# A change to a kernel

A Trainium2 kernel in raw Bass. Each change is traced through the code before it is run; then its result is given, and at the end why.

## The inputs

From the reference program:

~~~python
D_MODEL = 1024
BATCH = 1
SEQ = 1024
DEPTH = 2
N_MIXERS = 2
ROPE_THETA = 500000.0
NORM_EPS = 1e-6
Q_BLOCK = 128
MLA_HEADS = 16
MLA_Q_LORA = 384
MLA_KV_LORA = 256
MLA_NOPE = 64
MLA_ROPE = 32
MLA_V = 64
MLA_QK = MLA_NOPE + MLA_ROPE
MLA_DOWN = MLA_Q_LORA + MLA_KV_LORA + MLA_ROPE
DIFF_HEADS = 8
DIFF_HEAD_DIM = 64
DIFF_V = 2 * DIFF_HEAD_DIM
DIFF_ROPE = DIFF_HEAD_DIM // 4
DIFF_QK_WIDTH = DIFF_HEADS * 2 * DIFF_HEAD_DIM
DIFF_V_WIDTH = DIFF_HEADS * DIFF_V
DIFF_QKV = 2 * DIFF_QK_WIDTH + DIFF_V_WIDTH
D_FF = 2816
CONV_WIDTH = 3
N_MLA_LAYERS = (DEPTH + N_MIXERS - 1) // N_MIXERS
N_DIFF_LAYERS = DEPTH // N_MIXERS
kernel_name = 'hybrid_mla_diffattn_convffn_encoder'
_drawn_inputs = setup_inputs
def setup_inputs(seed: int = 0) -> dict:
    key = jax.random.key(seed)
    ks = jax.random.split(key, 24)
    f32 = jnp.float32
    def dense(k, lead, fan_in, fan_out):
        return jax.random.normal(k, lead + (fan_in, fan_out), f32) * fan_in ** -0.5
    def gain(k, shape):
        return 1.0 + 0.02 * jax.random.normal(k, shape, f32)
    na, nb = (N_MLA_LAYERS,), (N_DIFF_LAYERS,)
    return {
        'x': jax.random.normal(ks[0], (BATCH, SEQ, D_MODEL), f32),
        'positions': jnp.broadcast_to(jnp.arange(SEQ, dtype=jnp.int32), (BATCH, SEQ)),
        'attn_norm_g': gain(ks[1], (DEPTH, D_MODEL)),
        'ffn_norm_g': gain(ks[2], (DEPTH, D_MODEL)),
        'final_norm_g': gain(ks[3], (D_MODEL,)),
        'mla_w_down': dense(ks[4], na, D_MODEL, MLA_DOWN),
        'mla_q_norm_g': gain(ks[5], na + (MLA_Q_LORA,)),
        'mla_kv_norm_g': gain(ks[6], na + (MLA_KV_LORA,)),
        'mla_w_uq': dense(ks[7], na, MLA_Q_LORA, MLA_HEADS * MLA_QK),
        'mla_w_ukv': dense(ks[8], na, MLA_KV_LORA, MLA_HEADS * (MLA_NOPE + MLA_V)),
        'mla_w_o': dense(ks[9], na, MLA_HEADS * MLA_V, D_MODEL),
        'diff_w_qkv': dense(ks[10], nb, D_MODEL, DIFF_QKV),
        'diff_lam_q1': 0.1 * jax.random.normal(ks[11], nb + (DIFF_HEAD_DIM,), f32),
        'diff_lam_k1': 0.1 * jax.random.normal(ks[12], nb + (DIFF_HEAD_DIM,), f32),
        'diff_lam_q2': 0.1 * jax.random.normal(ks[13], nb + (DIFF_HEAD_DIM,), f32),
        'diff_lam_k2': 0.1 * jax.random.normal(ks[14], nb + (DIFF_HEAD_DIM,), f32),
        'diff_w_o': dense(ks[15], nb, DIFF_V_WIDTH, D_MODEL),
        'ffn_w_up': dense(ks[16], (DEPTH,), D_MODEL, 2 * D_FF),
        'ffn_conv_w': jax.random.normal(ks[17], (DEPTH, CONV_WIDTH, 2 * D_FF), f32) * CONV_WIDTH ** -0.5,
        'ffn_conv_b': 0.02 * jax.random.normal(ks[18], (DEPTH, 2 * D_FF), f32),
        'ffn_w_down': dense(ks[19], (DEPTH,), D_FF, D_MODEL),
    }
def setup_inputs(seed=0):
    import zlib
    import numpy as np
    out = dict(_drawn_inputs(seed))
    spreads = {}
    factors = {'final_norm_g': 26.928,
     'mla_q_norm_g': 8.0,
     'mla_kv_norm_g': 8.0,
     'diff_lam_k2': 146.992,
     'ffn_norm_g': 8.0,
     'diff_lam_q1': 14.074,
     'diff_lam_k1': 38.126,
     'diff_lam_q2': 25.392,
     'ffn_conv_b': 8.0,
     'diff_w_qkv': 3.197,
     'diff_w_o': 3.214}
    for name, (base, spread) in spreads.items():
        noise = np.random.default_rng([zlib.crc32(name.encode()), seed]).standard_normal(out[name].shape)
        drawn = base * np.exp(spread * noise) if base else spread * noise
        out[name] = __import__('jax').numpy.asarray(drawn.astype(out[name].dtype))
    for name, factor in factors.items():
        out[name] = (out[name] * factor).astype(out[name].dtype)
    return out
~~~

## The kernel

This version passes the check below. Parts that the changes do not touch are left out, as marked.

~~~python
import math
from contextlib import ExitStack
import numpy as np
import concourse.bass as bass
from concourse import mybir
F32 = mybir.dt.float32
F32R = mybir.dt.float32r
I32 = mybir.dt.int32
ACT = mybir.ActivationFunctionType
ALU = mybir.AluOpType
AX_X = mybir.AxisListType.X
P = 128
D_MODEL = 1024
SEQ = 1024
HALF = 512
KT = D_MODEL // P
QT = SEQ // P
NORM_EPS = 1e-6
ROPE_THETA = 500000.0
MLA_HEADS, MLA_NOPE, MLA_ROPE, MLA_V = 16, 64, 32, 64
MLA_QK = MLA_NOPE + MLA_ROPE
MLA_Q_LORA, MLA_KV_LORA = 384, 256
CQ, CKV = MLA_Q_LORA // P, MLA_KV_LORA // P
MLA_UNITS = CQ + CKV + 1
MLA_SCALE = MLA_QK ** -0.5
DIFF_HEADS, DIFF_DIM = 8, 64
# ... lines 27 to 29 left out
DIFF_LAYER = 1
# ... lines 31 to 34 left out
V_ATTN_G, V_FFN_G, V_FINAL_G = 0, 2 * KT, 4 * KT
V_CQ_G = 5 * KT
V_CKV_G = V_CQ_G + CQ
V_CONV_W = V_CKV_G + CKV
V_CONV_B = V_CONV_W + 2 * 3 * 2 * FT
V_COLS = V_CONV_B + 2 * 2 * FT
C_IDENT, C_PAIR, C_ROPE = 0, P, 2 * P
C_COLS = C_ROPE + 12
# ... lines 43 to 51 left out
def need(eng, sem, count):
    if isinstance(count, int) and count <= 0:
        return
    eng.wait_ge(sem, count)
def flat(ap):
    return ap.rearrange("p a n -> p (a n)")
class Norm:
    def __init__(self, sem, tag, n, width, x, gain, hi, lo, sq, scaled, stat, psum_sum, psum_rstd,
                 per_tile=False, x_ready=None):
        self.n, self.width, self.x, self.gain, self.hi, self.lo = n, width, x, gain, hi, lo
# ... lines 62 to 132 stand in the diff
        self.loaded, self.hi_done, self.lo_done = sem(tag + "_loaded"), sem(tag + "_hi_done"), sem(tag + "_lo_done")
        self.used, self.count = used or sem(tag + "_used"), count
def load_weight(eng, w, n, source):
    need(eng, w.hi_done, n)
    need(eng, w.lo_done, n)
    eng.dma_start(w.raw[:], source).then_inc(w.loaded, 16)
def split_high(act, w, n, used=None):
    act.wait_ge(w.loaded, 16 * (n + 1))
    if not (isinstance(n, int) and n == 0):
        act.wait_ge(w.used, w.count(n) if used is None else used)
    act.activation(w.hi[:], w.raw[:], ACT.Copy).then_inc(w.hi_done, 1)
def split_low(pool, w, n):
    pool.wait_ge(w.hi_done, n + 1)
    pool.tensor_tensor(w.lo[:], w.raw[:], w.hi[:].bitcast(F32), ALU.subtract).then_inc(w.lo_done, 1)
# ... lines 147 to 153 left out
class Rope:
    def __init__(self, sem, tag, space):
        self.pos, self.whole = space[0].bitcast(I32), space[1].bitcast(I32)
        self.ang, self.k, self.k_hi, self.k_lo = space[2:6]
        self.chain, self.ready, self.table_done = sem(tag + "_chain"), sem(tag + "_ready"), sem(tag + "_table_done")
        self.base = 0
def rope_dve(dve, r, col, pos_ready, cst):
    c = [0]
    def step(ins):
        c[0] += 1
        ins.then_inc(r.chain, 1)
        dve.wait_ge(r.chain, r.base + c[0])
    freq, turn = cst[:, col:col + 1], cst[:, col + 1:col + 2]
    pos_ready(dve)
    step(dve.tensor_copy(r.ang, r.pos))
    step(dve.tensor_scalar(r.ang, r.ang, freq, None, ALU.mult))
    step(dve.tensor_scalar(r.whole, r.ang, 1.0 / _TWO_PI, turn, ALU.mult, ALU.add))
    step(dve.tensor_copy(r.k, r.whole))
    step(dve.tensor_scalar(r.whole, r.k, 1.0 / 4096.0, None, ALU.mult))
    step(dve.tensor_copy(r.k_hi, r.whole))
    step(dve.tensor_scalar(r.k_hi, r.k_hi, 4096.0, None, ALU.mult))
    step(dve.tensor_tensor(r.k_lo, r.k, r.k_hi, ALU.subtract))
    for part in (PI_1, PI_2, PI_3):
        for k in (r.k_hi, r.k_lo):
            step(dve.scalar_tensor_tensor(r.ang, k, -part, r.ang, ALU.mult, ALU.add))
    step(dve.scalar_tensor_tensor(r.ang, r.k, -PI_4, r.ang, ALU.mult, ALU.add))
    step(dve.tensor_scalar(r.ang, r.ang, cst[:, col + 2:col + 3], PI_SAFE, ALU.add, ALU.min))
    dve.tensor_scalar(r.ang, r.ang, -PI_SAFE, None, ALU.max).then_inc(r.ready, 1)
    r.base += c[0]
# ... lines 183 to 190 stand in the diff
        def sem(name):
            return nc.alloc_semaphore(name=tag + name)
        o_raw = sb("o_raw", [P, KT, SEQ], F32)
        slots = [WeightSlot(sem, sb, f"w{s}", [P, KT, P]) for s in range(2)]
        x_loaded = sem("x_loaded")
        o_loaded = [sem(f"o_loaded{k}") for k in range(KT)]
# ... lines 197 to 207 stand in the diff
            stat = sb("stat", [P, QT * KT], F32)
            total = c.enter_context(nc.psum_tensor(tag + "total", [P, HALF], F32))
            nm = Norm(sem, "n", KT, DIFF_V, lambda k: o_raw[:, k, :], lambda k: 1.0 - LAM_INIT,
                           lambda k: hh[:, k, :], lambda k: hl[:, k, :], [s[:] for s in sq],
                           [s[:] for s in scaled], stat, total[:, 0:QT * KT], [a[:] for a in acc],
                           per_tile=True, x_ready=lambda e, k: e.wait_ge(o_loaded[k], 16))
        block = c.enter_context(nc.Block())
        @block.sync
        def _(sp):
            for s in range(2):
                load_weight(sp, slots[s], 0, w_dram[s])
# ... lines 219 to 234 stand in the diff
                split_high(act, slots[s], 0)
            if normed:
                norm_act(act, nm)
# ... lines 238 to 247 stand in the diff
        @block.gpsimd
        def _(pool):
            for s in range(2):
                split_low(pool, slots[s], 0)
            if normed:
# ... lines 253 to 256 left out
        @block.vector
        def _(dve):
# ... lines 259 to 268 stand in the diff
                dve.wait_ge(slots[s].used, i + 1)
# ... lines 270 to 279 stand in the diff
                    add(i, s)
        @block.tensor
# ... lines 282 to 288 stand in the diff
                if not first:
                    pe.wait_ge(out_added, 2 * i + s - 1)
# ... lines 291 to 301 stand in the diff
            for s in range(2):
                unit(0, s, True)
# ... lines 304 to 306 left out
def ffn_phase(nc, layer, x, hh, hl, up_dram, down_dram, vecs, cst, ones):
    tag = f"ffn{layer}_"
    with ExitStack() as c:
        def sb(name, shape, dt):
            return c.enter_context(nc.sbuf_tensor(tag + name, shape, dt))
        def sem(name):
            return nc.alloc_semaphore(name=tag + name)
# ... lines 314 to 322 left out
        stat = sb("stat", [P, QT], F32)
        pre = [c.enter_context(nc.psum_tensor(f"{tag}pre{s}", [P, SEQ], F32)) for s in range(2)]
        acc = [c.enter_context(nc.psum_tensor(f"{tag}acc{s}", [P, HALF], F32)) for s in range(4)]
        NACC = len(acc)
# ... lines 327 to 331 left out
        nm = Norm(sem, "n", KT, D_MODEL, lambda k: x[:, k, :],
                       lambda k: vecs[:, V_FFN_G + KT * layer + k:V_FFN_G + KT * layer + k + 1],
                       lambda k: hh[:, k, :], lambda k: hl[:, k, :],
                       [conv[0][0][:], conv[0][1][:]],
                       [y[0][:], y[1][:], conv[1][0][:], conv[1][1][:]], stat, acc[0][:, 0:QT], [pre[1][:]])
# ... lines 337 to 408 left out
        def _(dve):
# ... lines 410 to 417 left out
            def step(g, parity, first, last):
                for j in range(2):
                    pair = 2 * g + j
                    for s in range(2):
                        cv = conv[s][j]
                        dve.wait_ge(centre_done[s], pair + 1)
                        dve.scalar_tensor_tensor(cv[:, 1:SEQ], pre[s][:, 0:SEQ - 1],
                                                 vec(V_CONV_W + 2 * FT * 3 * layer, s, pair),
                                                 cv[:, 1:SEQ], ALU.mult, ALU.add).then_inc(left_done[s], 1)
                        dve.wait_ge(left_done[s], pair + 1)
                        dve.scalar_tensor_tensor(cv[:, 0:SEQ - 1], pre[s][:, 1:SEQ],
                                                 vec(V_CONV_W + 2 * FT * (3 * layer + 2), s, pair),
                                                 cv[:, 0:SEQ - 1], ALU.mult, ALU.add).then_inc(conv_done[s], 1)
# ... lines 431 to 434 left out
                    dve.tensor_tensor(y[j][:], conv[0][j][:], conv[1][j][:], ALU.mult).then_inc(y_done, 1)
# ... lines 436 to 440 left out
        def _(pe):
            norm_pe(pe, nm, ones, cst[:, C_IDENT:C_IDENT + P])
            def project_down(g, parity):
# ... lines 444 to 446 left out
                for m in range(KT):
                    for half in range(2):
# ... lines 449 to 451 left out
                        for z in range(2):
                            mm = three_passes(pe, acc[n % NACC][:], down[z].hi[:, m, :], down[z].lo[:, m, :],
                                              y_hi[parity][z][:, cols], y_lo[parity][z][:, cols],
                                              z == 0, z == 1)
                        mm.then_inc(acc_ready, 1)
            def step(g, parity, first, last):
                for j in range(2):
                    pair = 2 * g + j
                    for s in range(2):
                        wait_weight(pe, up[s], pair)
# ... lines 462 to 473 stand in the diff
                if not first:
                    project_down(g - 1, 1 - parity)
            groups(pe, step)
            project_down(GROUPS - 1, (GROUPS - 1) % 2)
class Latent:
    def __init__(self, sb):
        self.c_hi = sb("lat_c_hi", [P, CQ + CKV, SEQ], F32R)
# ... lines 481 to 487 stand in the diff
            return c.enter_context(nc.sbuf_tensor(tag + name, shape, dt))
        def sem(name):
            return nc.alloc_semaphore(name=tag + name)
        def psum(name, cols):
            return c.enter_context(nc.psum_tensor(tag + name, [P, cols], F32))
        slots = [WeightSlot(sem, sb, f"w{s}", [P, KT, P]) for s in range(2)]
        raw = sb("raw", [P, CQ + CKV, SEQ], F32)
        space = [x[:, k, :] for k in range(KT)]
        r = Rope(sem, "rope", space)
# ... lines 497 to 503 stand in the diff
        total, spare = psum("total", HALF), psum("spare", HALF)
        rstd = psum("rstd", SEQ)
        nm = Norm(sem, "mn", KT, D_MODEL, lambda k: x[:, k, :],
                       lambda k: vecs[:, V_ATTN_G + k:V_ATTN_G + k + 1],
# ... lines 508 to 522 stand in the diff
            for k in range(KT):
# ... lines 524 to 533 stand in the diff
            for s in range(2):
                split_high(act, slots[s], 0)
            rope_act(act, r, 0, C_ROPE, cst, table[:])
            for m in range(MLA_UNITS - 1):
                act.wait_ge(slots[m % 2].used, m // 2 + 1)
# ... lines 539 to 572 stand in the diff
            norm_pe(pe, nm, ones, ident)
            for m in range(MLA_UNITS):
                w = slots[m % 2]
                wait_weight(pe, w, m // 2)
                need(pe, unit_taken, m - 1)
# ... lines 578 to 597 stand in the diff
    HT = QT
    with ExitStack() as c:
        def sb(name, shape, dt):
            return c.enter_context(nc.sbuf_tensor(tag + name, shape, dt))
        def sem(name):
            return nc.alloc_semaphore(name=tag + name)
        def psum(name, cols):
            return c.enter_context(nc.psum_tensor(tag + name, [P, cols], F32))
        proj_ready = sem("proj_ready")
        w = WeightSlot(sem, sb, "w", [P, CQ + CKV, P], proj_ready, lambda n: 5 * n - 1)
# ... lines 608 to 825 left out
        def _(pe):
# ... lines 827 to 846 left out
            def slot(h, parity, t, n, first, scores, more):
                if scores:
# ... lines 849 to 860 left out
                    mm.then_inc(scores_ready, 1)
                if not (first and t < LAG_T) and (scores or t < LAG_T):
                    m, tm = n - LAG_T, (t - LAG_T) % HT
                    pe.wait_ge(probs_scaled, m + 1)
                    for half in range(2):
# ... lines 866 to 870 left out
                        mm.then_inc(turned, 1)
                if t % 2 == 1 and not (first and t < LAG_V):
# ... lines 873 to 883 left out
                    mm.then_inc(o_ready, 1)
# ... lines 885 to 890 left out
            def head(h, parity, first, last):
                for t in range(HT):
                    slot(h, parity, t, HT * h + t, first, True, not last)
# ... lines 894 to 896 left out
                give_kv(0, half)
# ... lines 898 to 904 stand in the diff
        lat = Latent(sb)
        table = sb("lat_table", [P, SEQ], F32)
        with ExitStack() as d:
# ... lines 908 to 914 stand in the diff
    LAG_V = 5
    HT = QT
    with ExitStack() as c:
        def sb(name, shape, dt):
            return c.enter_context(nc.sbuf_tensor(tag + name, shape, dt))
        def sem(name):
            return nc.alloc_semaphore(name=tag + name)
        def psum(name, cols):
            return c.enter_context(nc.psum_tensor(tag + name, [P, cols], F32))
# ... lines 924 to 940 left out
        passed, through = sb("passed", [P, 1], F32), sb("through", [P, 1], F32)
        lam = sb("lam", [P, 4, DIFF_DIM], F32)
        lam_prod, lam_dot, neg_lam = sb("lam_prod", [P, 2, DIFF_DIM], F32), sb("lam_dot", [P, 2], F32), sb("neg_lam", [P, 1], F32)
        stat = sb("stat", [P, QT], F32)
# ... lines 945 to 958 left out
        gain = V_ATTN_G + KT * DIFF_LAYER
        nm = Norm(sem, "n", KT, D_MODEL, lambda k: x[:, k, :],
                       lambda k: vecs[:, gain + k:gain + k + 1],
                       lambda k: hh[:, k, :], lambda k: hl[:, k, :], [v32[:], o_out[:]],
                       [p[:] for p in p0 + p1], stat, o_ps[:, 0:QT], [s_ps[1][:]])
        K0, K1, Q0, V0, V1, Q1, TURN0, TURN1 = range(8)
# ... lines 965 to 972 left out
        ROT = {K0: 0, K1: 1, Q0: 2, Q1: 3}
# ... lines 974 to 1181 left out
        def _(dve):
# ... lines 1183 to 1212 left out
            def slot(h, parity, t, n, first, scores, more):
# ... lines 1214 to 1220 left out
                if scores:
# ... lines 1222 to 1233 left out
                    dve.reciprocal(inv_sum[:, col:col + 2], row_sum[:, col:col + 2]).then_inc(inv_ready, 1)
                if turn:
                    for half in range(2):
                        dve.wait_ge(pt_hi_done, 2 * n + (half - 1))
                        part = (slice(None), slice(4 * half, 4 * half + 4), slice((tm % 2) * P, (tm % 2 + 1) * P))
                        dve.tensor_tensor(pt_lo[(tm // 2) % 2][part], turn_ps[half][:].rearrange("p (k m) -> p k m", m=P),
                                          pt_hi[(tm // 2) % 2][part].bitcast(F32), ALU.subtract).then_inc(pt_lo_done, 1)
# ... lines 1241 to 1252 left out
            dve.tensor_tensor(lam_prod[:], lam[:, 0:4:2, :], lam[:, 1:4:2, :], ALU.mult).then_inc(lam_step, 1)
# ... lines 1254 to 1262 left out
            dve.scalar_tensor_tensor(neg_lam[:], lam_dot[:, 1:2], -LAM_INIT, lam_dot[:, 0:1], ALU.add,
                                     ALU.subtract).then_inc(lam_step, 1)
# ... lines 1265 to 1267 left out
        def _(pe):
            def project(h, use, w, content):
                half = use in SECOND
                cols = slice(half * HALF, (half + 1) * HALF)
# ... lines 1272 to 1279 stand in the diff
            def turn_v(h, use):
                pe.wait_ge(proj_taken, bank(h, use))
                for k in range(4):
                    k0 = (4 * (use - TURN0) + k) * P
                    mm = pe.transpose(proj_ps[:, k * P:(k + 1) * P], v32[:, k0:k0 + P],
                                      cst[:, C_IDENT:C_IDENT + P])
                mm.then_inc(proj_ready, 1)
            def values(h, t):
# ... lines 1288 to 1292 left out
                for k in range(QT):
                    mm = three_passes(pe, o_ps[:, 0:2 * P], v_hi[:, k, :], v_lo[:, k, :],
                                      pt_hi[b][:, k, :], pt_lo[b][:, k, :], k == 0, k == QT - 1)
                mm.then_inc(o_ready, 1)
            def slot(h, parity, t, n, first, scores, more):
                if scores:
# ... lines 1299 to 1303 left out
                    for m in range(2):
# ... lines 1305 to 1311 left out
                        mm.then_inc(scores_ready, 1)
# ... lines 1313 to 1316 left out
                if not (first and t == 0) and (scores or t == 0):
                    pe.wait_ge(mixed, n)
                    for half in range(2):
# ... lines 1320 to 1324 left out
                        mm.then_inc(turned, 1)
# ... lines 1326 to 1345 left out
def final_norm_phase(nc, x, out_dram, vecs, cst, ones):
    tag = "fin_"
    with ExitStack() as c:
        def sb(name, shape, dt):
            return c.enter_context(nc.sbuf_tensor(tag + name, shape, dt))
        def sem(name):
            return nc.alloc_semaphore(name=tag + name)
        sq = [sb(f"sq{i}", [P, SEQ], F32) for i in range(2)]
        stat = sb("stat", [P, QT], F32)
        total = c.enter_context(nc.psum_tensor(tag + "total", [P, HALF], F32))
        rstd = c.enter_context(nc.psum_tensor(tag + "rstd", [P, SEQ], F32))
        staging = sb("staging", [P, KT, SEQ], F32)
        stored = sem("stored")
        nm = Norm(sem, "n", KT, D_MODEL, lambda k: x[:, k, :],
                       lambda k: vecs[:, V_FINAL_G + k:V_FINAL_G + k + 1], None, None,
                       [s[:] for s in sq], [staging[:, k, :] for k in range(KT)], stat,
                       total[:, 0:QT], [rstd[:]])
        block = c.enter_context(nc.Block())
# ... lines 1364 to 1370 stand in the diff
        def _(act):
            norm_act(act, nm)
        @block.vector
        def _(dve):
            norm_dve(dve, nm)
        @block.tensor
        def _(pe):
            norm_pe(pe, nm, ones, cst[:, C_IDENT:C_IDENT + P])
def encoder_trunk(nc, x, pos, vecs_in, consts_in, mla_down, mla_heads, mla_o, up0, down0, diff_qkv,
                  lam, diff_o, up1, down1, out):
    attn_dram = nc.dram_tensor("head_outputs", (KT, P, SEQ), F32, kind="Internal").ap()
    diff_dram = nc.dram_tensor("diff_outputs", (KT, P, SEQ), F32, kind="Internal").ap()
    x_spill = nc.dram_tensor("x_spill", (P, KT, SEQ), F32, kind="Internal").ap()
    table_dram = nc.dram_tensor("rope_tables", (2, P, SEQ), F32, kind="Internal").ap()
    with ExitStack() as c:
        def sb(name, shape, dt):
            return c.enter_context(nc.sbuf_tensor(name, shape, dt))
        vecs, cst, ones = sb("vecs", [P, V_COLS], F32), sb("cst", [P, C_COLS], F32), sb("ones", [P, 1], F32)
        loaded = c.enter_context(nc.semaphore("small_loaded"))
        ones_set = c.enter_context(nc.semaphore("ones_set"))
        with nc.Block() as block:
            @block.sync
            def _(sp):
                sp.dma_start(vecs[:], vecs_in).then_inc(loaded, 16)
                sp.dma_start(cst[:], consts_in).then_inc(loaded, 16)
                sp.wait_ge(loaded, 32)
            @block.vector
            def _(dve):
# ... lines 1399 to 1409 stand in the diff
        project_phase(nc, "do_", xs, hh, hl, diff_o, vecs, cst, ones, diff_dram, x_spill, True)
        ffn_phase(nc, 1, xs, hh, hl, up1, down1, vecs, cst, ones)
        final_norm_phase(nc, xs, out, vecs, cst, ones)
# ... lines 1413 to 1420 left out
def pack_mla(w_down, w_uq, w_ukv):
    rope = MLA_Q_LORA + MLA_KV_LORA + np.arange(MLA_ROPE)
# ... lines 1423 to 1436 left out
    tables = c[:, C_ROPE:].reshape(P, 3, 4)
# ... lines 1438 to 1441 left out
    half = MLA_ROPE // 2
# ... lines 1443 to 1446 left out
    half = DIFF_ROPE // 2
# ... lines 1448 to 1476 left out
        "mla_down": down, "mla_heads": heads, "mla_o": pack_tiles(w["mla_w_o"][0]),
# ... lines 1478 to 1491 left out
~~~

## The check

Each version is built for the chip and then run in the instruction-level simulator with its race detector on. The run must end, and the outputs must be finite and agree with the reference within bounds. A version can fail by a data race, a semaphore race, a deadlock, NaN or inf, wrong values, a read of memory that it has not written, or a refusal by the build. The simulator fills memory that was never written with NaN and refuses most reads of bytes that still belong to an earlier tile.

## Change 1, to the kernel above

~~~diff
--- before.py
+++ after.py
@@ -62,71 +62,141 @@
         self.sq, self.scaled, self.stat = sq, scaled, stat
         self.psum_sum, self.psum_rstd = psum_sum, psum_rstd
         self.per_tile, self.x_ready = per_tile, x_ready
-        self.cols = QT * (n if per_tile else 1)
+        self.steps = [(k, h) for k in range(n) for h in range(2)] if per_tile else \
+                     [(k, h) for h in range(2) for k in range(n)]
         self.sq_ready, self.sq_summed = sem(tag + "_sq_ready"), sem(tag + "_sq_summed")
         self.mean_ready, self.root_ready = sem(tag + "_mean_ready"), sem(tag + "_root_ready")
         self.rstd_ready, self.spread = sem(tag + "_rstd_ready"), sem(tag + "_rstd_spread")
         self.scaled_ready, self.hi_ready = sem(tag + "_scaled_ready"), sem(tag + "_hi_ready")
         self.lo_even, self.lo_odd = sem(tag + "_lo_even"), sem(tag + "_lo_odd")
-def norm_act(act, nm):
-    for k in range(nm.n):
-        if nm.x_ready:
-            nm.x_ready(act, k)
-        need(act, nm.sq_summed, k - 1)
-        act.activation(nm.sq[k % 2], nm.x(k), ACT.Square).then_inc(nm.sq_ready, 1)
-    act.wait_ge(nm.mean_ready, 1)
-    act.activation(nm.stat[:, 0:nm.cols], nm.stat[:, 0:nm.cols], ACT.Sqrt).then_inc(nm.root_ready, 1)
-    if nm.hi is None:
+    def step_no(self, k, half):
+        return self.steps.index((k, half))
+    def lo_count(self, k, half):
+        done = self.steps[:self.step_no(k, half) + 1]
+        return sum(1 for q, _ in done if q % 2 == k % 2)
+    def scaled_part(self, k, half):
+        return self.scaled[k % len(self.scaled)][:, half * HALF:(half + 1) * HALF]
+    def stat_cols(self, k):
+        return self.stat[:, QT * k:QT * (k + 1)] if self.per_tile else self.stat[:, 0:QT]
+    def sum_cols(self, k):
+        return self.psum_sum[:, QT * k:QT * (k + 1)] if self.per_tile else self.psum_sum[:, 0:QT]
+def norm_square(act, nm, k):
+    if nm.x_ready:
+        nm.x_ready(act, k)
+    need(act, nm.sq_summed, k - len(nm.sq) + 1)
+    act.activation(nm.sq[k % len(nm.sq)], nm.x(k), ACT.Square).then_inc(nm.sq_ready, 1)
+def norm_root(act, nm, k=0):
+    act.wait_ge(nm.mean_ready, k + 1)
+    act.activation(nm.stat_cols(k), nm.stat_cols(k), ACT.Sqrt).then_inc(nm.root_ready, 1)
+def norm_high(act, nm, k, half):
+    i = nm.step_no(k, half)
+    act.wait_ge(nm.scaled_ready, i + 1)
+    act.activation(nm.hi(k)[:, half * HALF:(half + 1) * HALF], nm.scaled_part(k, half),
+                   ACT.Copy).then_inc(nm.hi_ready, 1)
+def norm_act(act, nm, squares=True):
+    if nm.per_tile:
+        for k in range(nm.n + 2):
+            if k < nm.n:
+                norm_square(act, nm, k)
+            if 1 <= k <= nm.n:
+                norm_root(act, nm, k - 1)
+            if k >= 2:
+                for half in range(2):
+                    norm_high(act, nm, k - 2, half)
         return
-    for k in range(nm.n):
-        act.wait_ge(nm.scaled_ready, k + 1)
-        act.activation(nm.hi(k), nm.scaled[k % len(nm.scaled)], ACT.Copy).then_inc(nm.hi_ready, 1)
-def norm_low(eng, nm, k, done):
-    eng.wait_ge(nm.hi_ready, k + 1)
-    eng.tensor_tensor(nm.lo(k), nm.scaled[k % len(nm.scaled)], nm.hi(k).bitcast(F32), ALU.subtract).then_inc(done, 1)
-def norm_dve(dve, nm):
-    dve.wait_ge(nm.sq_summed, nm.n)
-    dve.tensor_scalar(nm.stat[:, 0:nm.cols], nm.psum_sum, 1.0 / nm.width, NORM_EPS,
+    if squares:
+        for k in range(nm.n):
+            norm_square(act, nm, k)
+        norm_root(act, nm)
+    if nm.hi is not None:
+        for k, half in nm.steps:
+            norm_high(act, nm, k, half)
+def norm_low(eng, nm, k, half, done):
+    eng.wait_ge(nm.hi_ready, nm.step_no(k, half) + 1)
+    cols = slice(half * HALF, (half + 1) * HALF)
+    eng.tensor_tensor(nm.lo(k)[:, cols], nm.scaled_part(k, half), nm.hi(k)[:, cols].bitcast(F32),
+                      ALU.subtract).then_inc(done, 1)
+def norm_mean(dve, nm, k=0):
+    dve.wait_ge(nm.sq_summed, k + 1 if nm.per_tile else nm.n)
+    dve.tensor_scalar(nm.stat_cols(k), nm.sum_cols(k), 1.0 / nm.width, NORM_EPS,
                       ALU.mult, ALU.add).then_inc(nm.mean_ready, 1)
-    dve.wait_ge(nm.root_ready, 1)
-    dve.reciprocal(nm.stat[:, 0:nm.cols], nm.stat[:, 0:nm.cols]).then_inc(nm.rstd_ready, 1)
-    for k in range(nm.n):
-        dve.wait_ge(nm.spread, k + 1 if nm.per_tile else 1)
-        if nm.hi is not None:
-            last = k - len(nm.scaled)
-            need(dve, nm.hi_ready, last + 1)
-            need(dve, nm.lo_odd if k % 2 else nm.lo_even, last // 2 + 1)
-        rstd = nm.psum_rstd[k % 2 if nm.per_tile else 0]
-        dve.scalar_tensor_tensor(nm.scaled[k % len(nm.scaled)], nm.x(k), nm.gain(k), rstd,
-                                 ALU.mult, ALU.mult).then_inc(nm.scaled_ready, 1)
-        if nm.hi is not None and k % 2 == 0 and k >= 1:
-            norm_low(dve, nm, k - 1, nm.lo_odd)
-    if nm.hi is not None and nm.n % 2 == 0:
-        norm_low(dve, nm, nm.n - 1, nm.lo_odd)
+def norm_rstd(dve, nm, k=0):
+    dve.wait_ge(nm.root_ready, k + 1)
+    dve.reciprocal(nm.stat_cols(k), nm.stat_cols(k)).then_inc(nm.rstd_ready, 1)
+def norm_scale(dve, nm, k, half):
+    cols = slice(half * HALF, (half + 1) * HALF)
+    dve.wait_ge(nm.spread, k + 1 if nm.per_tile else 1)
+    last = k - len(nm.scaled)
+    if nm.hi is not None and last >= 0:
+        dve.wait_ge(nm.hi_ready, nm.step_no(last, half) + 1)
+        dve.wait_ge(nm.lo_odd if last % 2 else nm.lo_even, nm.lo_count(last, half))
+    rstd = nm.psum_rstd[k % 2 if nm.per_tile else 0]
+    dve.scalar_tensor_tensor(nm.scaled_part(k, half), nm.x(k)[:, cols], nm.gain(k), rstd[:, cols],
+                             ALU.mult, ALU.mult).then_inc(nm.scaled_ready, 1)
+def norm_apply(dve, nm):
+    late = None
+    for k, half in nm.steps:
+        norm_scale(dve, nm, k, half)
+        if late:
+            norm_low(dve, nm, *late, nm.lo_odd)
+        late = (k, half) if nm.hi is not None and k % 2 else None
+    if late:
+        norm_low(dve, nm, *late, nm.lo_odd)
+def norm_dve(dve, nm, squares=True):
+    if nm.per_tile:
+        for k in range(nm.n + 2):
+            if k < nm.n:
+                norm_mean(dve, nm, k)
+            if 1 <= k <= nm.n:
+                norm_rstd(dve, nm, k - 1)
+            if k >= 2:
+                for half in range(2):
+                    norm_scale(dve, nm, k - 2, half)
+                if k % 2:
+                    for half in range(2):
+                        norm_low(dve, nm, k - 2, half, nm.lo_odd)
+        return
+    if squares:
+        norm_mean(dve, nm)
+        norm_rstd(dve, nm)
+    norm_apply(dve, nm)
 def norm_pool(pool, nm):
-    for k in range(0, nm.n, 2):
-        norm_low(pool, nm, k, nm.lo_even)
-def norm_pe(pe, nm, ones, ident):
-    for k in range(nm.n):
-        pe.wait_ge(nm.sq_ready, k + 1)
-        for t in range(QT):
-            col = t + (QT * k if nm.per_tile else 0)
-            mm = pe.matmul(nm.psum_sum[:, col:col + 1], nm.sq[k % 2][:, t * P:(t + 1) * P], ones[:, 0:1],
-                           start=(k == 0 and t == 0), stop=(nm.per_tile or k == nm.n - 1),
-                           skip_group_check=True)
-        mm.then_inc(nm.sq_summed, 1)
-    pe.wait_ge(nm.rstd_ready, 1)
-    for k in range(nm.n if nm.per_tile else 1):
-        need(pe, nm.scaled_ready, k - 1)
-        out = nm.psum_rstd[k % 2 if nm.per_tile else 0]
-        for t in range(QT):
-            col = t + QT * k
-            mm = pe.matmul(out[:, t * P:(t + 1) * P], nm.stat[:, col:col + 1].to_broadcast([P, P]),
-                           ident, start=(t % 4 == 0), stop=(t % 4 == 3), skip_group_check=True)
-        mm.then_inc(nm.spread, 1)
-def norm_wait(pe, nm, k):
-    pe.wait_ge(nm.hi_ready, k + 1)
-    pe.wait_ge(nm.lo_odd if k % 2 else nm.lo_even, k // 2 + 1)
+    for k, half in nm.steps:
+        if k % 2 == 0:
+            norm_low(pool, nm, k, half, nm.lo_even)
+def norm_sum(pe, nm, k, ones):
+    pe.wait_ge(nm.sq_ready, k + 1)
+    for t in range(QT):
+        mm = pe.matmul(nm.sum_cols(k)[:, t:t + 1], nm.sq[k % len(nm.sq)][:, t * P:(t + 1) * P], ones[:, 0:1],
+                       start=(k == 0 and t == 0), stop=(nm.per_tile or k == nm.n - 1),
+                       skip_group_check=True)
+    mm.then_inc(nm.sq_summed, 1)
+def norm_spread(pe, nm, ident, k=0):
+    pe.wait_ge(nm.rstd_ready, k + 1)
+    if nm.per_tile:
+        need(pe, nm.scaled_ready, 2 * (k - 1))
+    out = nm.psum_rstd[k % 2 if nm.per_tile else 0]
+    for t in range(QT):
+        mm = pe.matmul(out[:, t * P:(t + 1) * P], nm.stat_cols(k)[:, t:t + 1].to_broadcast([P, P]),
+                       ident, start=(t % 4 == 0), stop=(t % 4 == 3), skip_group_check=True)
+    mm.then_inc(nm.spread, 1)
+def norm_pe(pe, nm, ones, ident, squares=True):
+    if nm.per_tile:
+        for k in range(nm.n + 1):
+            if k < nm.n:
+                norm_sum(pe, nm, k, ones)
+            if k >= 1:
+                norm_spread(pe, nm, ident, k - 1)
+        return
+    if squares:
+        for k in range(nm.n):
+            norm_sum(pe, nm, k, ones)
+    norm_spread(pe, nm, ident)
+def norm_wait(pe, nm, k, half):
+    pe.wait_ge(nm.hi_ready, nm.step_no(k, half) + 1)
+    pe.wait_ge(nm.lo_odd if k % 2 else nm.lo_even, nm.lo_count(k, half))
+def norm_done(eng, nm):
+    eng.wait_ge(nm.scaled_ready, 2 * nm.n)
 class WeightSlot:
     def __init__(self, sem, sb, tag, shape, used=None, count=lambda n: n):
         self.raw, self.hi, self.lo = sb(tag + "_raw", shape, F32), sb(tag + "_hi", shape, F32R), sb(tag + "_lo", shape, F32R)
@@ -183,8 +253,7 @@
 def rope_act(act, r, n, col, cst, table):
     act.wait_ge(r.ready, n + 1)
     act.activation(table, r.ang, ACT.Sin, scale=cst[:, col + 3:col + 4]).then_inc(r.table_done, 1)
-def project_phase(nc, tag, x, hh, hl, w_dram, vecs, cst, ones, attn_dram, x_dram, normed,
-                  pos_dram=None, table_dram=None):
+def project_phase(nc, tag, x, hh, hl, w_dram, vecs, cst, ones, attn_dram, x_dram, normed):
     with ExitStack() as c:
         def sb(name, shape, dt):
             return c.enter_context(nc.sbuf_tensor(tag + name, shape, dt))
@@ -197,11 +266,6 @@
         o_hi, o_lo = sem("o_hi"), sem("o_lo")
         out_added = sem("out_added")
         acc = [c.enter_context(nc.psum_tensor(f"{tag}acc{s}", [P, SEQ], F32)) for s in range(2)]
-        if table_dram is not None:
-            space = sb("rope_space", [P, 6, SEQ], F32)
-            rope = Rope(sem, "rope", [space[:, i, :] for i in range(6)])
-            table = sb("table", [P, 2, SEQ], F32)
-            pos_loaded, tables_stored = sem("pos_loaded"), sem("tables_stored")
         if normed:
             sq = [sb(f"sq{i}", [P, SEQ], F32) for i in range(2)]
             scaled = [sb(f"scaled{i}", [P, SEQ], F32) for i in range(2)]
@@ -219,16 +283,9 @@
             for k in range(KT):
                 sp.dma_start(o_raw[:, k, :], attn_dram[k]).then_inc(o_loaded[k], 16)
             sp.dma_start(x[:], x_dram).then_inc(x_loaded, 16)
-            if table_dram is not None:
-                sp.dma_start(rope.pos, pos_dram.partition_broadcast(P)).then_inc(pos_loaded, 16)
             with sp.Fori(1, KT // 2) as i:
                 for s in range(2):
                     load_weight(sp, slots[s], i, w_dram[bass.ds(2 * i + s, 1)].rearrange("a p k m -> (a p) k m"))
-            if table_dram is not None:
-                sp.wait_ge(rope.table_done, 2)
-                for i in range(2):
-                    sp.dma_start(table_dram[i], table[:, i, :]).then_inc(tables_stored, 16)
-                sp.wait_ge(tables_stored, 32)
         @block.scalar
         def _(act):
             for s in range(2):
@@ -238,10 +295,9 @@
             else:
                 for k in range(KT):
                     act.wait_ge(o_loaded[k], 16)
-                    act.activation(hh[:, k, :], o_raw[:, k, :], ACT.Copy).then_inc(o_hi, 1)
-            if table_dram is not None:
-                for i in range(2):
-                    rope_act(act, rope, i, C_ROPE + 4 * (i + 1), cst, table[:, i, :])
+                    act.activation(hh[:, k, 0:HALF], o_raw[:, k, 0:HALF], ACT.Copy).then_inc(o_hi, 1)
+                for k in range(KT):
+                    act.activation(hh[:, k, HALF:SEQ], o_raw[:, k, HALF:SEQ], ACT.Copy).then_inc(o_hi, 1)
             with act.Fori(1, KT // 2) as i:
                 for s in range(2):
                     split_high(act, slots[s], i)
@@ -259,10 +315,12 @@
             if normed:
                 norm_dve(dve, nm)
             else:
-                for k in range(KT):
-                    dve.wait_ge(o_hi, k + 1)
-                    dve.tensor_tensor(hl[:, k, :], o_raw[:, k, :], hh[:, k, :].bitcast(F32),
-                                      ALU.subtract).then_inc(o_lo, 1)
+                for half in range(2):
+                    for k in range(KT):
+                        cols = slice(half * HALF, (half + 1) * HALF)
+                        dve.wait_ge(o_hi, KT * half + k + 1)
+                        dve.tensor_tensor(hl[:, k, cols], o_raw[:, k, cols], hh[:, k, cols].bitcast(F32),
+                                          ALU.subtract).then_inc(o_lo, 1)
             dve.wait_ge(x_loaded, 16)
             def add(i, s):
                 m = 2 * i + s
@@ -270,10 +328,6 @@
                 xm = flat(x[:, bass.ds(m, 1), :])
                 dve.tensor_tensor(xm, xm, acc[s][:], ALU.add).then_inc(out_added, 1)
             for s in range(2):
-                if table_dram is not None:
-                    if s == 1:
-                        dve.wait_ge(rope.table_done, 1)
-                    rope_dve(dve, rope, C_ROPE + 4 * (s + 1), lambda e: e.wait_ge(pos_loaded, 16), cst)
                 add(0, s)
             with dve.Fori(1, KT // 2) as i:
                 for s in range(2):
@@ -282,7 +336,7 @@
         def _(pe):
             if normed:
                 norm_pe(pe, nm, ones, cst[:, C_IDENT:C_IDENT + P])
-                pe.wait_ge(nm.scaled_ready, KT)
+                norm_done(pe, nm)
             def unit(i, s, first):
                 w = slots[s]
                 wait_weight(pe, w, i)
@@ -291,11 +345,11 @@
                 for half in range(2):
                     cols = slice(half * HALF, (half + 1) * HALF)
                     for k in range(KT):
-                        if first and s == 0 and half == 0:
+                        if first and s == 0:
                             if normed:
-                                norm_wait(pe, nm, k)
+                                norm_wait(pe, nm, k, half)
                             else:
-                                pe.wait_ge(o_lo, k + 1)
+                                pe.wait_ge(o_lo, KT * half + k + 1)
                         mm = three_passes(pe, acc[s][:, cols], w.hi[:, k, :], w.lo[:, k, :],
                                           hh[:, k, cols], hl[:, k, cols], k == 0, k == KT - 1)
                 mm.then_inc(w.used, 1)
@@ -462,12 +516,12 @@
                         if not (first and j == 0):
                             pe.wait_ge(conv_done[s], pair)
                         elif s == 1:
-                            pe.wait_ge(nm.scaled_ready, KT)
+                            norm_done(pe, nm)
                         for half in range(2):
                             cols = slice(half * HALF, (half + 1) * HALF)
                             for k in range(KT):
-                                if first and j == 0 and s == 0 and half == 0:
-                                    norm_wait(pe, nm, k)
+                                if first and j == 0 and s == 0:
+                                    norm_wait(pe, nm, k, half)
                                 mm = three_passes(pe, pre[s][:, cols], up[s].hi[:, k, :], up[s].lo[:, k, :],
                                                   hh[:, k, cols], hl[:, k, cols], k == 0, k == KT - 1)
                         mm.then_inc(up[s].used, 1)
@@ -481,7 +535,7 @@
         self.c_lo = sb("lat_c_lo", [P, CQ + CKV, SEQ], F32R)
         self.key_hi = [sb(f"lat_key_hi{b}", [P, SEQ], F32R) for b in range(2)]
         self.key_lo = [sb(f"lat_key_lo{b}", [P, SEQ], F32R) for b in range(2)]
-def mla_down_phase(nc, x, hh, hl, down_dram, x_dram, pos_dram, vecs, cst, ones, lat, table):
+def mla_down_phase(nc, x, hh, hl, down_dram, x_dram, pos_dram, table_dram, vecs, cst, ones, lat, table):
     tag = "mdn_"
     with ExitStack() as c:
         def sb(name, shape, dt):
@@ -497,7 +551,7 @@
         turned = space[3]
         stat = [sb(f"stat{i}", [P, QT], F32) for i in range(3)]
         x_loaded = [sem(f"x_loaded{k}") for k in range(KT)]
-        pos_loaded = sem("pos_loaded")
+        pos_loaded, tables_stored = sem("pos_loaded"), sem("tables_stored")
         unit_taken, key_turned, key_summed, key_hi, key_lo = [
             sem(n) for n in ("unit_taken", "key_turned", "key_summed", "key_hi", "key_lo")]
         acc = [psum(f"acc{s}", SEQ) for s in range(2)]
@@ -508,15 +562,16 @@
                        lambda k: hh[:, k, :], lambda k: hl[:, k, :], [raw[:, 0, :], raw[:, 1, :]],
                        [raw[:, 2, :], raw[:, 3, :], raw[:, 4, :], table[:]], stat[0], total[:, 0:QT],
                        [rstd[:]], x_ready=lambda e, k: e.wait_ge(x_loaded[k], 16))
-        def small_norm(name, first, n, width, gain_col, i, psum_sum, space):
+        def small_norm(name, first, n, width, gain_col, i, psum_sum, psum_rstd, sq):
             return Norm(sem, name, n, width, lambda k: raw[:, first + k, :],
-                             lambda k: vecs[:, gain_col + k:gain_col + k + 1],
-                             lambda k: lat.c_hi[:, first + k, :], lambda k: lat.c_lo[:, first + k, :],
-                             space[0:2], space[2:4], stat[i], psum_sum, [rstd[:]])
-        nq = small_norm("qn", 0, CQ, MLA_Q_LORA, V_CQ_G, 1, spare[:, 0:QT],
-                        [space[i] for i in (0, 1, 3, 7)])
-        nkv = small_norm("kvn", CQ, CKV, MLA_KV_LORA, V_CKV_G, 2, total[:, 0:QT],
-                         [space[i] for i in (4, 5, 2, 6)])
+                        lambda k: vecs[:, gain_col + k:gain_col + k + 1],
+                        lambda k: lat.c_hi[:, first + k, :], lambda k: lat.c_lo[:, first + k, :],
+                        sq, [raw[:, first + k, :] for k in range(n)], stat[i], psum_sum, [psum_rstd])
+        tables = space[6:8]
+        nq = small_norm("qn", 0, CQ, MLA_Q_LORA, V_CQ_G, 1, spare[:, 0:QT], rstd[:],
+                        [space[i] for i in (0, 1, 4)])
+        nkv = small_norm("kvn", CQ, CKV, MLA_KV_LORA, V_CKV_G, 2, total[:, 0:QT], acc[1][:],
+                         [space[i] for i in (5, 2)])
         block = c.enter_context(nc.Block())
         @block.sync
         def _(sp):
@@ -524,10 +579,14 @@
                 sp.dma_start(x[:, k, :], x_dram[:, k, :]).then_inc(x_loaded[k], 16)
             for m in range(2):
                 load_weight(sp, slots[m], 0, down_dram[m])
-            sp.wait_ge(nm.scaled_ready, KT)
+            norm_done(sp, nm)
             sp.dma_start(r.pos, pos_dram.partition_broadcast(P)).then_inc(pos_loaded, 16)
             for m in range(2, MLA_UNITS):
                 load_weight(sp, slots[m % 2], m // 2, down_dram[m])
+            for i in range(2):
+                sp.wait_ge(r.table_done, i + 2)
+                sp.dma_start(table_dram[i], tables[i]).then_inc(tables_stored, 16)
+            sp.wait_ge(tables_stored, 32)
         @block.scalar
         def _(act):
             norm_act(act, nm)
@@ -539,34 +598,47 @@
                 act.activation(raw[:, m, :], acc[m % 2][:], ACT.Copy).then_inc(unit_taken, 1)
                 if m + 2 < MLA_UNITS:
                     split_high(act, slots[m % 2], m // 2 + 1)
+                if m == 1:
+                    rope_act(act, r, 1, C_ROPE + 4, cst, tables[0])
+            rope_act(act, r, 2, C_ROPE + 8, cst, tables[1])
+            for small in (nq, nkv):
+                for k in range(small.n):
+                    norm_square(act, small, k)
+            norm_root(act, nq)
+            norm_root(act, nkv)
             act.wait_ge(key_summed, 1)
             for b in range(2):
                 act.activation(lat.key_hi[b][64:P, :], acc[0][64:P, :], ACT.Copy).then_inc(key_hi, 1)
-            act.wait_ge(unit_taken, MLA_UNITS)
-            norm_act(act, nkv)
-            norm_act(act, nq)
+            norm_act(act, nq, squares=False)
+            norm_act(act, nkv, squares=False)
         @block.gpsimd
         def _(pool):
             norm_pool(pool, nm)
             for m in range(MLA_UNITS):
                 split_low(pool, slots[m % 2], m // 2)
+            norm_pool(pool, nq)
             norm_pool(pool, nkv)
-            norm_pool(pool, nq)
         @block.vector
         def _(dve):
             norm_dve(dve, nm)
-            dve.wait_ge(nm.lo_even, KT // 2)
-            rope_dve(dve, r, C_ROPE, lambda e: e.wait_ge(pos_loaded, 16), cst)
-            dve.wait_ge(r.table_done, 1)
+            dve.wait_ge(nm.lo_even, KT)
+            for i in range(3):
+                need(dve, r.table_done, i)
+                rope_dve(dve, r, C_ROPE + 4 * i, lambda e: e.wait_ge(pos_loaded, 16), cst)
+            norm_mean(dve, nq)
             m = MLA_UNITS - 1
             dve.wait_ge(slots[m % 2].used, m // 2 + 1)
+            dve.wait_ge(r.table_done, 3)
             dve.tensor_tensor(turned, acc[m % 2][:], table[:], ALU.mult).then_inc(unit_taken, 1)
+            norm_mean(dve, nkv)
+            norm_rstd(dve, nq)
+            norm_rstd(dve, nkv)
             for b in range(2):
                 dve.wait_ge(key_hi, 2)
                 dve.tensor_tensor(lat.key_lo[b][64:P, :], acc[0][64:P, :],
                                   lat.key_hi[b][64:P, :].bitcast(F32), ALU.subtract).then_inc(key_lo, 1)
-            norm_dve(dve, nkv)
-            norm_dve(dve, nq)
+            norm_apply(dve, nq)
+            norm_apply(dve, nkv)
         @block.tensor
         def _(pe):
             ident = cst[:, C_IDENT:C_IDENT + P]
@@ -578,20 +650,22 @@
                 for half in range(2):
                     cols = slice(half * HALF, (half + 1) * HALF)
                     for k in range(KT):
-                        if m == 0 and half == 0:
-                            norm_wait(pe, nm, k)
+                        if m == 0:
+                            norm_wait(pe, nm, k, half)
                         mm = three_passes(pe, acc[m % 2][:, cols], w.hi[:, k, :], w.lo[:, k, :],
                                           hh[:, k, cols], hl[:, k, cols], k == 0, k == KT - 1)
                 mm.then_inc(w.used, 1)
+            for small in (nq, nkv):
+                for k in range(small.n):
+                    norm_sum(pe, small, k, ones)
             pe.wait_ge(unit_taken, MLA_UNITS)
             for half in range(2):
                 cols = slice(half * HALF, (half + 1) * HALF)
                 mm = pe.matmul(acc[0][:, cols], cst[:, C_PAIR:C_PAIR + P], turned[:, cols],
                                start=True, stop=True)
             mm.then_inc(key_summed, 1)
-            norm_pe(pe, nkv, ones, ident)
-            pe.wait_ge(nkv.scaled_ready, CKV)
-            norm_pe(pe, nq, ones, ident)
+            norm_spread(pe, nq, ident)
+            norm_spread(pe, nkv, ident)
 def mla_attention_phase(nc, lat, table, w_dram, cst, attn_dram):
     tag = "mat_"
     LAG_T, LAG_V = 2, 5
@@ -898,7 +972,7 @@
             pairs(pe, head)
             for t in range(LAG_V - 1):
                 slot(MLA_HEADS, 0, t, HT * MLA_HEADS + t, False, False, False)
-def latent_attention(nc, x_dram, pos_dram, down_dram, head_dram, attn_dram, vecs, cst, ones):
+def latent_attention(nc, x_dram, pos_dram, down_dram, head_dram, table_dram, attn_dram, vecs, cst, ones):
     with ExitStack() as c:
         def sb(name, shape, dt, **kw):
             return c.enter_context(nc.sbuf_tensor(name, shape, dt, **kw))
@@ -908,7 +982,7 @@
             x = d.enter_context(nc.sbuf_tensor("mdn_x", [P, KT, SEQ], F32))
             hh = d.enter_context(nc.sbuf_tensor("mdn_hh", [P, KT, SEQ], F32R))
             hl = d.enter_context(nc.sbuf_tensor("mdn_hl", [P, KT, SEQ], F32R))
-            mla_down_phase(nc, x, hh, hl, down_dram, x_dram, pos_dram, vecs, cst, ones, lat, table)
+            mla_down_phase(nc, x, hh, hl, down_dram, x_dram, pos_dram, table_dram, vecs, cst, ones, lat, table)
         mla_attention_phase(nc, lat, table, head_dram, cst, attn_dram)
 def diff_attention_phase(nc, x, hh, hl, w_dram, table_dram, lam_dram, x_dram, attn_dram, vecs, cst, ones):
     tag = "dif_"
@@ -1272,8 +1346,8 @@
                 wait_weight(pe, w, content)
                 need(pe, proj_taken, bank(h, use))
                 for k in range(KT):
-                    if isinstance(h, int) and h == 0 and use == K0:
-                        norm_wait(pe, nm, k)
+                    if isinstance(h, int) and h == 0 and use in (K0, K1):
+                        norm_wait(pe, nm, k, int(half))
                     mm = three_passes(pe, proj_ps[:], w.hi[:, k, :], w.lo[:, k, :], hh[:, k, cols],
                                       hl[:, k, cols], k == 0, k == KT - 1)
                 mm.then_inc(proj_ready, 1)
@@ -1364,7 +1438,7 @@
         @block.sync
         def _(sp):
             for k in range(KT):
-                sp.wait_ge(nm.scaled_ready, k + 1)
+                sp.wait_ge(nm.scaled_ready, nm.step_no(k, 1) + 1)
                 sp.dma_start(out_dram[:, k, :], staging[:, k, :]).then_inc(stored, 16)
             sp.wait_ge(stored, 16 * KT)
         @block.scalar
@@ -1399,11 +1473,11 @@
                 dve.memset(ones[:], 1.0).then_inc(ones_set, 1)
                 dve.wait_ge(ones_set, 1)
         with nc.cleanup_on_exit():
-            latent_attention(nc, x, pos, mla_down, mla_heads, attn_dram, vecs, cst, ones)
+            latent_attention(nc, x, pos, mla_down, mla_heads, table_dram, attn_dram, vecs, cst, ones)
         hh, hl = sb("hh", [P, KT, SEQ], F32R), sb("hl", [P, KT, SEQ], F32R)
         with nc.cleanup_on_exit():
             with nc.sbuf_tensor("x_first", [P, KT, SEQ], F32) as xs:
-                project_phase(nc, "mo_", xs, hh, hl, mla_o, vecs, cst, ones, attn_dram, x, False, pos, table_dram)
+                project_phase(nc, "mo_", xs, hh, hl, mla_o, vecs, cst, ones, attn_dram, x, False)
                 ffn_phase(nc, 0, xs, hh, hl, up0, down0, vecs, cst, ones)
         diff_attention_phase(nc, xs, hh, hl, diff_qkv, table_dram, lam, x_spill, diff_dram, vecs, cst, ones)
         xs = sb("x_second", [P, KT, SEQ], F32)
~~~

### Trace

1. Hunks in diff order.
 - `Norm`: work is split into column halves, with `steps`, `lo_count`, `scaled_part`, `stat_cols` and `sum_cols`. Per-tile mode becomes a three-stage loop on ACT, DVE and PE.
 - `project_phase`: rope work is removed, and `hh`/`hl` are split by halves with `o_hi`/`o_lo` counting 16.
 - `ffn_phase`, diff `project` and `final_norm_phase`: waits become half-aware.
 - `mla_down_phase`: three rope tables, `tables = space[6:8]`, a store to `table_dram`, small norms scaled in place in `raw`, squares moved earlier, and `acc[1]` as rstd for `nkv`.
 - `latent_attention` and `encoder_trunk`: an argument is passed through.

2. Half-major norm, n=8, four scaled slots. The order is (0,0)..(7,0),(0,1)..(7,1). At (0,1), `last = -4`, so there is no wait. Is slot 0 still being read? `scaled_part` selects columns 512..1023, which (0,0) and (4,0) never touch. At (4,1), `hi_ready` ≥ step_no(0,1)+1 = 9, and `lo_even` ≥ lo_count(0,1) = 5 (k=0,2,4,6, then 0). At (7,1) it waits for (3,1): `hi_ready` 12, `lo_odd` 6. DVE emitted the low for (3,1) after scaling (4,1), so there is no cycle. Both lo counters climb in step order on a single engine.

3. `project_phase`, not normed. ACT increments `o_hi` 1..8 for half 0 and 9..16 for half 1. DVE waits `KT * half + k + 1`, and PE waits the same count of `o_lo` in both halves of unit (0,0). The counts agree: 1, 8, 9, 16.

4. ffn, diff and final. In ffn the s=0 unit waits every (k,half), and `norm_done` waits 16 before `pre[1]` is overwritten. In diff, `use in (K0, K1)` waits with `int(half)`; the definition of `SECOND` is left out. In final, the store waits step_no(k,1)+1 = 9..16, after both halves are staged.

5. `mla_down_phase` rope. Position load follows `norm_done`, so `x` is dead. DVE waits `nm.lo_even` ≥ 8 (4 even tiles × 2), so Pool's reads of raw 2 and raw 4 are over. Rope i waits `table_done` ≥ i before overwriting `ang`. `pos` in space[0] survives until `nq` squares write there, after `rope_act` 2 waited `r.ready` ≥ 3. Tables in space[6] and [7] have no other writer, and SP waits `table_done` 2 and 3, then both stores. PSUM is 4+1+1+2 = 8 banks.

6. Does the small-norm ordering deadlock? DVE: mean nq, turned, mean nkv, rstd nq, rstd nkv, key_lo. ACT: squares, root nq, root nkv, key_hi. PE: six units, sums, then `unit_taken` 6. Mean nq needs units, squares and sums; turned needs unit 5, already issued; root nkv needs mean nkv, after turned. No cycle. `acc[1]` as rstd is written after `unit_taken` 6, so the DVE read for `turned` is over.

7. The removed `act.wait_ge(unit_taken, MLA_UNITS)`: did it protect ACT's own reads of `raw`? ACT writes `raw[:, m, :]` and `norm_square` reads it. At m=4 ACT waited for unit 4, before which PE needed `unit_taken` 3, so raw 0, 1 and 2 have landed. For raw 3 and 4, read by `nkv`, `sq_summed` counts are 0 or less and `rope_act` 2 waits only `r.ready`. No wait covers these two reads. Intervening ACT instructions stand between writer and reader. The Trainium skill's measured warning on same-engine read-after-write is for short distances and says one intervening DVE op removed it there; it does not settle this distance on ACT. This stays an open risk.

8. Per-tile norm of `do_`. `total[:, 0:QT * KT]` is 64 fp32 columns, one bank. Previously the single mean waited for all eight sums. Now DVE runs `norm_mean(k)` while PE goes on summing into the same bank. Is mean(k) ordered before sum(k+1)?
 - Middle trip, k=3: PE issues sum(3), spread(2), sum(4). Spread(2) waits `rstd_ready` ≥ 3, incremented by rstd(2), which DVE issues after mean(3). The Trainium skill gives DVE as strict FIFO with the next unheld-free op draining first, so the pipelined trips have a chain.
 - Last trip, k=7: there is no later sum.
 - First trip: PE at k=0 does sum(0) only, because `if k >= 1` skips the spread. At k=1 it goes straight to sum(1), whose only wait is `sq_ready` ≥ 2.

9. Follow that first trip. ACT at k=0 does only square(0). At k=1 it does square(1), with `sq_summed` needed at 1-2+1 = 0, hence no wait; root(0), the one that waits for mean(0), comes afterwards. So `sq_ready` reaches 2 without mean(0). DVE mean(0) starts at `sq_summed` 1, exactly when PE is free to begin sum(1). Mean(0) reads columns 0..7 and sum(1) writes columns 8..15 of the same bank, on all partitions. Nothing orders them.

10. Do disjoint columns excuse it? The Trainium skill's PSUM page says a TensorE write against a VectorE read in one bank and quadrant collides even at disjoint columns, and must be guarded by bank. If square(1) completes while PE is still in sum(0), the two accesses start together.

11. Rest of the per-tile loop. Spread(k) waits `scaled_ready` ≥ 2(k-1), which covers both halves of tile k-2, the previous user of that `acc`. At k=2 this is 2. `norm_done` waits 16 before unit 0 overwrites `acc`. DVE scale(3) needs the low of tile 1, emitted in the preceding odd trip. These close.

12. Weighing. The first finding is the unordered `total` bank pair: mean(0) on DVE and sum(1) on PE, in the first trip of the `do_` norm. The unguarded ACT reads of raw 3 and 4 are met earlier but are less certain; both point to the same kind of failure. Values and waits otherwise agree. The forecast is a data race, most likely a PSUM bank conflict.

Verdict before the run: it fails with a data race (chance of passing: 27 in 100).

### Result

The version failed with a data race.

~~~text
RaceCondition: Single-core race (core 0)
READ(mdn_raw) without proper synchronization with prior op WRITE(mdn_raw) which is Activation instruction #36, but this READ is only synchronized with Activation instructions through #35.
Prior Instruction I-186 : ACT Activation wait:S[mdn_w1_used]>=2 out=[dt.float32@mdn_raw_set+3072:[[5120, 128], [1, 1024]]] in=[dt.float32@mdn_acc1_set:[[1024, 128], [1, 1024]], 0, 1, 0] func=ActivationFunctionType.Copy  update:S[mdn_unit_taken]++1
Current Instruction I-197 : ACT Activation out=[dt.float32@mdn_x_set+5120:[[8192, 128], [1, 1024]]] in=[dt.float32@mdn_raw_set+3072:[[5120, 128], [1, 1024]], 0, 1, 0] func=ActivationFunctionType.Square  update:S[mdn_kvn_sq_ready]++1
~~~

## Trying a fix

Step 7 found it. ACT instruction #36, I-186, writes `mdn_raw` at offset 3072, tile 3. I-197, the first `nkv` square, reads it synchronized only through #35. Five ACT copies increment `unit_taken`; a wait for all 6 would deadlock behind `norm_mean(dve, nq)`, so `MLA_UNITS - 1` is needed.

~~~diff
--- before.py
+++ after.py
@@ -602,4 +602,5 @@
                     rope_act(act, r, 1, C_ROPE + 4, cst, tables[0])
             rope_act(act, r, 2, C_ROPE + 8, cst, tables[1])
+            act.wait_ge(unit_taken, MLA_UNITS - 1)
             for small in (nq, nkv):
                 for k in range(small.n):
~~~

The wait covers the writes of raw tiles 3 and 4 before any small-norm square. All five counted increments come from earlier ACT copies, so it cannot deadlock. The sixth, from `turned`, follows mean nq on DVE, which needs squares issued after the wait, so it is ordered. The main remaining risk is the `total` bank shared by mean(0) and sum(1) in the `do_` norm, which this patch leaves alone and the first fault may have hidden. Chance of passing: 66 in 100.

The patched version failed with a data race.

~~~text
RaceCondition: Single-core race (core 0)
WRITE(mdn_x) without proper synchronization with prior op READ(mdn_x) which is Activation instruction #39, but this WRITE is only synchronized with Activation instructions through #38.
Prior Instruction I-193 : ACT Activation wait:S[mdn_rope_ready]>=3 out=[dt.float32@mdn_x_set+7168:[[8192, 128], [1, 1024]]] in=[dt.float32@mdn_x_set+2048:[[8192, 128], [1, 1024]], 0, dt.float32@cst_set+267:[[268, 128], [1, 1]], 0] func=ActivationFunctionType.Sin  update:S[mdn_rope_table_done]++1
Current Instruction I-199 : ACT Activation out=[dt.float32@mdn_x_set+2048:[[8192, 128], [1, 1024]]] in=[dt.float32@mdn_raw_set+4096:[[5120, 128], [1, 1024]], 0, 1, 0] func=ActivationFunctionType.Square  update:S[mdn_kvn_sq_ready]++1
~~~

### A second try, on top of the first

The first fault is gone; a second one that it hid now shows. ACT instruction #39, I-193, is `rope_act` 2: it reads `r.ang`, `space[2]`, offset 2048 of `mdn_x`. I-199 is the second `nkv` square, reading raw tile 4 and writing the same `space[2]`, synchronized only through #38. The change put the square buffers `(5, 2)` right behind the table, and the `unit_taken` wait counts only copies issued before that Sin. `rope_act` already increments `table_done`, so the squares need its count 3; a wait keeps the buffer plan, where every other x tile is in use. Step 9 names another missing wait of the change: sum(k) writes the bank of `total` that mean(k-1) reads. `norm_sum` therefore waits for `mean_ready` k in per-tile mode.

~~~diff
--- before.py
+++ after.py
@@ -167,4 +167,6 @@
 def norm_sum(pe, nm, k, ones):
     pe.wait_ge(nm.sq_ready, k + 1)
+    if nm.per_tile:
+        need(pe, nm.mean_ready, k)
     for t in range(QT):
         mm = pe.matmul(nm.sum_cols(k)[:, t:t + 1], nm.sq[k % len(nm.sq)][:, t * P:(t + 1) * P], ones[:, 0:1],
@@ -603,4 +605,5 @@
             rope_act(act, r, 2, C_ROPE + 8, cst, tables[1])
             act.wait_ge(unit_taken, MLA_UNITS - 1)
+            act.wait_ge(r.table_done, 3)
             for small in (nq, nkv):
                 for k in range(small.n):
~~~

Three tables give `table_done` exactly 3, all incremented before the wait, so it closes the overwrite without a cycle. Mean(k-1) needs only sums already issued, and mean(k) follows sum(k), so the new bank wait neither deadlocks nor races on its count. The square buffers in tiles 0, 1, 4 and 5 are released by `rope_ready` 3. Left-out parts of the diff and ffn phases could still hide a fault behind these. Chance of passing: 80 in 100.

The patched version passed the check.

The pass bears out the `table_done` wait. It does not prove the `norm_sum` wait, which was never tested alone, and the patched version was not run on a chip. The patch cures the faults, with some extra order: once count 3 is awaited, `MLA_UNITS - 1` is likely redundant, so "is needed" overstates it. "needs only sums already issued" is false: DVE also issues rstd(k-3) and scale(k-4) before mean(k-1). The `norm_sum` wait adds an order only for sum(1): for k of 2 or more, spread(k-2), issued before sum(k), already waits for rstd(k-2), which DVE issues after mean(k-1).

## Why change 1 failed

The rule comes from the messages: this checker wants a completion wait or an explicit drain between accesses of two ACT instructions to the same bytes, a read after a write and a write after a read alike. For such a pair queue order is not enough.

Before the change, `act.wait_ge(unit_taken, MLA_UNITS)` covered the reads of `raw`, since it counted all five copies. The overwrite did not exist on ACT: no square was written to `space[2]`. DVE wrote it as a scaled slot of `nkv`, after its own wait for `table_done` 1, the Sin that read `r.ang`.

In the changed code, ACT's wait at m=4 reaches raw 0 to 2, since unit 4 on PE needed `unit_taken` 3. Tiles 3 and 4 stayed uncovered. The repair's waits are real orderings.

Harm on a chip is unclear for the read: the Trainium skill reports stale same-engine reads, but one intervening DVE op removed them, and here six ACT instructions stand between for tile 3.

`total` has its own rule, from the skill's PSUM page: TensorE writes and VectorE reads must be ordered by bank. Before, the single mean came after all eight sums.

The trace in hindsight. The verdict, a data race, came true, but by the pair that the trace ranked second. Step 7 was right about it: it names the removed wait and the uncovered tiles 3 and 4, and its counts recompute. The first run settles its doubt for the checker only.

Step 12's forecast, "most likely a PSUM bank conflict", is false: the run reported `mdn_raw`, which is in SBUF. Its "Values and waits otherwise agree" is false too. The second run showed an overwrite of `space[2]` after `rope_act` 2 had read it, and step 5, which followed `space[0]`, `space[6]` and `space[7]`, did not follow `space[2]` to the `nkv` squares.

Step 8, "the next unheld-free op draining first", is false: the skill says that only a held instruction waits for all earlier ones to finish. Step 1's "three-stage loop on ACT, DVE and PE" is false for PE: the per-tile loop of `norm_pe` has two stages, `norm_sum` and `norm_spread`.

Mean(0) against sum(1), steps 9 and 10, follows from the code, but no run tested it: the first two stopped in the `mdn_` phase, and the patched version orders the pair. Step 4 rested on the left-out `SECOND`.

To carry over. When a change moves reads earlier on an engine, reuses a buffer or deletes a wait, recount which of that engine's own earlier writes and reads any remaining wait or drain proves complete, tile by tile, and, on an engine other than PE, treat an uncovered same-engine read-after-write or write-after-read as a race for this checker.
